# A change to a kernel

A Trainium2 kernel in raw Bass. Each change is traced through the code before it is run; then its result is given, and at the end why.

## The inputs

From the reference program:

~~~python
D_MODEL = 1024
BATCH = 1
SEQ = 512
DEPTH = 2
GRID_W = 64
CTX_LEN = 256
N_EVEN = (DEPTH + 1) // 2
N_ODD = DEPTH // 2
EPS = 1e-6
NEG_INF = -1e30
ROPE_THETA = 10000.0
BLOCK = 128
HG_WIDTH = D_MODEL // 2
HG_HEAD_DIM = 128
HG_HEADS = HG_WIDTH // HG_HEAD_DIM
HG_CHUNK = 64
SW_HEAD_DIM = 64
SW_Q_HEADS = (D_MODEL // 2) // SW_HEAD_DIM
SW_KV_HEADS = 2
WINDOW = 128
AB_CUTS = [HG_WIDTH, 2 * HG_WIDTH, 3 * HG_WIDTH, 4 * HG_WIDTH, 5 * HG_WIDTH,
           5 * HG_WIDTH + SW_Q_HEADS * SW_HEAD_DIM,
           5 * HG_WIDTH + (SW_Q_HEADS + SW_KV_HEADS) * SW_HEAD_DIM]
AB_IN = 5 * HG_WIDTH + (SW_Q_HEADS + 2 * SW_KV_HEADS) * SW_HEAD_DIM
AB_MIX = HG_WIDTH + SW_Q_HEADS * SW_HEAD_DIM
GA_HEAD_DIM = 128
GA_Q_HEADS = D_MODEL // GA_HEAD_DIM
GA_KV_HEADS = 2
GA_CUTS = [GA_Q_HEADS * GA_HEAD_DIM, (GA_Q_HEADS + GA_KV_HEADS) * GA_HEAD_DIM]
GA_IN = (GA_Q_HEADS + 2 * GA_KV_HEADS) * GA_HEAD_DIM
PEER_HEADS = 8
PEER_N_KEYS = 128
PEER_KEY_DIM = 256
def setup_inputs(seed: int = 0) -> dict:
    key = jax.random.key(seed)
    ks = jax.random.split(key, 24)
    d = D_MODEL
    return {
        'x': _normal(ks[0], (BATCH, SEQ, d), 1.0),
        'c': _normal(ks[1], (BATCH, d), 1.0),
        'ctx': _normal(ks[2], (BATCH, CTX_LEN, d), 1.0),
        'c_ctx': _normal(ks[3], (d,), 1.0),
        'ada_w': _normal(ks[4], (DEPTH, d, 6 * d), 0.5 * d ** -0.5),
        'ada_b': _normal(ks[5], (DEPTH, 6 * d), 0.01),
        'norm_mix_g': 1.0 + _normal(ks[6], (DEPTH, d), 0.05),
        'norm_ffn_g': 1.0 + _normal(ks[7], (DEPTH, d), 0.05),
        'ab_w_in': _normal(ks[8], (N_EVEN, d, AB_IN), d ** -0.5),
        'ab_w_out': _normal(ks[9], (N_EVEN, AB_MIX, d), AB_MIX ** -0.5),
        'hg_lb_logits': _normal(ks[10], (N_EVEN + 1, HG_WIDTH), 1.0),
        'hg_norm_g': 1.0 + _normal(ks[11], (N_EVEN, HG_HEAD_DIM), 0.05),
        'sw_sink': _normal(ks[12], (N_EVEN, SW_Q_HEADS), 0.5),
        'ga_w_in': _normal(ks[13], (N_ODD, d, GA_IN), d ** -0.5),
        'ga_w_out': _normal(ks[14], (N_ODD, GA_Q_HEADS * GA_HEAD_DIM, d), (GA_Q_HEADS * GA_HEAD_DIM) ** -0.5),
        'ga_q_norm_g': 1.0 + _normal(ks[15], (N_ODD, GA_HEAD_DIM), 0.05),
        'ga_k_norm_g': 1.0 + _normal(ks[16], (N_ODD, GA_HEAD_DIM), 0.05),
        'peer_w_q': _normal(ks[17], (DEPTH, d, PEER_HEADS * PEER_KEY_DIM), d ** -0.5),
        'peer_sub_keys': _normal(ks[18], (DEPTH, PEER_HEADS, 2, PEER_N_KEYS, PEER_HALF), PEER_HALF ** -0.5),
        'peer_u': _normal(ks[19], (DEPTH, PEER_N_EXPERTS, d), d ** -0.5),
        'peer_v': _normal(ks[20], (DEPTH, PEER_N_EXPERTS, d), 1.0),
        'final_norm_g': 1.0 + _normal(ks[21], (d,), 0.05),
    }
def setup_inputs(seed=0):
    import zlib
    import numpy as np
    out = dict(_drawn_inputs(seed))
    spreads = {}
    factors = {'sw_sink': 8.0, 'ga_q_norm_g': 8.0, 'ga_k_norm_g': 8.0}
    for name, (base, spread) in spreads.items():
        noise = np.random.default_rng([zlib.crc32(name.encode()), seed]).standard_normal(out[name].shape)
        drawn = base * np.exp(spread * noise) if base else spread * noise
        out[name] = jnp.asarray(drawn.astype(out[name].dtype))
    for name, factor in factors.items():
        out[name] = (out[name] * factor).astype(out[name].dtype)
    return out
~~~

## The kernel

This version passes the check below. Parts that the changes do not touch are left out, as marked.

~~~python
from contextlib import ExitStack
import numpy as np
import concourse.bass as bass
from concourse import mybir
P = 128
D = 1024
DC = D // P
NX, NCTX = 512, 256
T = NX + NCTX
NT = T // P
NTX = NX // P
EPS = 1e-6
# ... lines 13 to 23 left out
KEYS = 128
EXPERTS = KEYS * KEYS
PH = 8
TOPK = 16
PICKS = PH * TOPK
# ... lines 29 to 43 left out
class Core:
# ... lines 45 to 48 left out
    def opener(self, ctx, phase):
# ... lines 50 to 56 left out
        def sb(name, shape, dt=F32):
            return ctx.enter_context(nc.sbuf_tensor(f"{phase}_{name}", shape, dt))
        def ps(name, shape, dt=F32):
            return ctx.enter_context(nc.psum_tensor(f"{phase}_{name}", shape, dt))
# ... lines 61 to 71 left out
def wait_plain(engine, sem, value, passed):
    engine.wait_ge(sem, value)
    if not isinstance(value, int):
        engine.sem_inc(passed, 1)
# ... lines 76 to 81 left out
MOD_GROUPS = 6 * D // MOD_GC
MOD_FIRST = 2 * D // MOD_GC
MOD_EARLY = [(0, g) for g in range(MOD_FIRST)]
MOD_LATE = [(0, g) for g in range(MOD_FIRST, MOD_GROUPS)] + [(1, g) for g in range(MOD_GROUPS)]
def add_bias(core, layer, lo, hi, sums):
    bias = core.vecs[:, V_BIAS + 48 * layer + lo:V_BIAS + 48 * layer + hi]
    return core.nc.vector.tensor_tensor(core.modc[:, layer, :, lo:hi].rearrange("p k m -> p m k"),
                                        sums.rearrange("p (m k) -> p m k", k=2),
                                        bias.unsqueeze(2).to_broadcast([P, hi - lo, 2]), ALU.add)
def apply_gain(core, layer, part):
    gain = (V_GMIX if part == 1 else V_GFFN) + 8 * layer
    for kind in range(2):
        v = core.modc[:, layer, kind, part * 8:part * 8 + 8]
        last = core.nc.vector.scalar_tensor_tensor(out=v, in0=v, scalar=1.0, in1=core.vecs[:, gain:gain + 8],
                                                   op0=ALU.add, op1=ALU.mult)
    return last
class Modulation:
# ... lines 99 to 112 left out
    def load(self, sp):
        for n, (layer, g) in enumerate(self.groups):
# ... lines 115 to 117 left out
            src = self.core.dram["ada_w"][layer].rearrange("(c p) n -> p c n", p=P)
            sp.dma_start(self.w[:, n % self.RING], src[:, :, g * MOD_GC:(g + 1) * MOD_GC]).then_inc(
# ... lines 120 to 158 left out
def modulation(core):
    nc = core.nc
    with ExitStack() as ctx:
        sb, ps, sem = core.opener(ctx, "mod")
# ... lines 163 to 166 left out
        square = sb("square", [P, D])
# ... lines 168 to 187 left out
        def _(act):
            for i in range(NT):
                src = core.dram["x"][i * P:(i + 1) * P, :] if i < NTX else core.dram["ctx"][(i - NTX) * P:(i - NTX + 1) * P, :]
                act.dma_start(core.h[:, i, :], src).then_inc(s_x[i], 16)
# ... lines 192 to 196 left out
            for i in range(NT):
# ... lines 198 to 202 left out
                nc.scalar.activation(ssq[:, i:i + 1], ssq[:, i:i + 1], ACT.Sqrt, scale=1.0 / D,
                                     bias=core.eps[:]).then_inc(s_std, 1)
        @block.vector
        def _(dve):
# ... lines 207 to 211 left out
            nc.vector.tensor_tensor(core.pairs[:], core.ident[0:4, 0:2], core.ident[0:4, 2:4], ALU.add)
# ... lines 213 to 217 left out
            link(nc.vector.tensor_scalar(t2, t2, 1.0, None, ALU.add))
            link(nc.vector.reciprocal(t2, t2))
            link(nc.vector.tensor_tensor(silu[:].rearrange("p c k -> p (c k)"), t2, core.vecs[:, V_C:V_C + 16],
                                         ALU.mult))
# ... lines 222 to 224 left out
            link(nc.vector.tensor_tensor(lbw[:, 8:12], lbw[:, 0:4], lbw[:, 4:8], ALU.add))
            link(nc.vector.reciprocal(lbw[:, 8:12], lbw[:, 8:12]))
            link(nc.vector.tensor_tensor(core.lb[:, 0:4], lbw[:, 0:4], lbw[:, 8:12], ALU.mult))
            link(nc.vector.tensor_scalar(core.lb[:, 4:8], core.lb[:, 0:4], -1.0, 1.0, ALU.mult, ALU.add))
            count = len(MOD_EARLY)
            for n in range(count + 1):
# ... lines 231 to 235 left out
                if i >= 0:
                    dve.wait_ge(s_std, i + 1)
                    link(nc.vector.reciprocal(ssq[:, i:i + 1], ssq[:, i:i + 1]))
                    link(nc.vector.tensor_scalar(core.h[:, i, :], core.h[:, i, :], ssq[:, i:i + 1], None, ALU.mult))
# ... lines 240 to 242 left out
class LateModulation(Modulation):
    def __init__(self, core, sb, ps, sem):
        super().__init__(core, MOD_LATE, sb, ps, sem)
        self.rows = sb("modrows", [96, 2, P])
        self.s_modc, self.s_turned = sem("modc"), sem("turned")
        self.s_rows, self.s_out = sem("modrows_made"), sem("modrows_out")
    def store(self, sp):
        for layer in range(2):
            sp.wait_ge(self.s_rows, layer + 1)
            sp.dma_start(self.core.dram["modr"][layer].rearrange("k (r q) -> (k r) q", q=P),
                         self.rows[:, layer, :]).then_inc(self.s_out, 16)
# ... lines 254 to 265 left out
        for layer in range(2):
# ... lines 267 to 270 left out
    def move_rows(self, dve):
        dve.wait_ge(self.s_turned, 1)
        for layer in range(2):
            self.core.nc.vector.tensor_copy(self.rows[:, layer, :],
                                            self.bank[0:96, layer * P:(layer + 1) * P]).then_inc(self.s_rows, 1)
def project(core, layer, feat, featT, tokV, ntok_cols, q_tiles, sums=None):
# ... lines 277 to 290 left out
    with ExitStack() as ctx:
        sb, ps, sem = core.opener(ctx, f"proj{layer}")
# ... lines 293 to 298 left out
        if layer == 0:
            aT = tokV[:].rearrange("p i n -> p (i n)")[:, 0:2 * D].rearrange("p (a c t) -> p a c t", a=2, t=P)
        else:
            aT = sb("aT", [P, 2, DC, P])[:]
        xn = featT[:, feat - 3:feat, :].rearrange("p m t -> p (m t)")[:, 0:2 * D].rearrange("p (a d) -> p a d", a=2)
# ... lines 304 to 320 left out
        def evacuate(eng, i):
            kind = 0 if i < NTX else 1
            if i >= 2:
                eng.wait_ge(s_aL, i - 1)
            for g in groups(i):
                eng.wait_ge(s_tr, g + 1)
                for c2 in range(2):
                    c = 2 * (g % 4) + c2
                    last = nc.scalar.activation(aT[:, i % 2, c, :], pt[:, g % 4, c2 * P:(c2 + 1) * P],
                                                ACT.Identity, scale=core.modc[:, layer, kind, 8 + c:9 + c],
                                                bias=core.modc[:, layer, kind, c:c + 1])
# ... lines 332 to 340 left out
        def _(sp):
            values = wtd.rearrange("p (c n) -> p c n", c=DC)
            for n, m in enumerate(order):
                if n >= WR:
                    sp.wait_ge(s_wL, n - WR + 1)
                if m < feat:
                    src = wfd[m].rearrange("p (c n) -> p c n", c=DC)
                else:
                    src = values[:, :, (m - feat) * P:(m - feat + 1) * P]
                sp.dma_start(wf[:, n % WR], src).then_inc(s_wf[n % WR], 16)
# ... lines 351 to 364 left out
        def _(act):
            for i in range(NT):
# ... lines 367 to 374 left out
                nc.scalar.activation(rstd[:, i:i + 1], ssq[:, i:i + 1], ACT.Sqrt, scale=1.0 / D,
# ... lines 376 to 381 left out
            def move_unit(n):
                m = order[n]
                act.wait_ge(s_f, n + 1)
                src = pf[:, n % 2].rearrange("p a n -> p (a n)")[:, 0:width(m)]
# ... lines 386 to 392 left out
                nc.scalar.activation(dst, src, ACT.Copy).then_inc(s_fe[n % 2], 1)
# ... lines 394 to 410 left out
        def _(dve):
# ... lines 412 to 422 left out
            for i in range(NT):
# ... lines 424 to 433 left out
                nc.vector.tensor_scalar(xn[:, i % 2, :], h[:, i, :], rstd[:, i:i + 1], None,
                                        ALU.mult).then_inc(s_xn, 1)
# ... lines 436 to 446 left out
            def gate(m):
                e, r = work[:, 0, m % 2], work[:, 1, m % 2]
                dve.wait_ge(s_exp, m + 1)
                link(nc.vector.tensor_scalar(r, e, 1.0, None, ALU.add))
                link(nc.vector.reciprocal(r, r))
                if is_forget(m):
                    hd = (m - F_FF) % HG_HEADS
                    lb, omlb = core.lb[:, hd:hd + 1], core.lb[:, 4 + hd:5 + hd]
                    link(nc.vector.scalar_tensor_tensor(out=featT[:, m, :], in0=e, scalar=omlb, in1=r,
                                                        op0=ALU.mult, op1=ALU.mult))
                    nc.vector.tensor_scalar(r, r, omlb, lb, ALU.mult, ALU.add).then_inc(s_forget, 1)
                else:
                    link(nc.vector.tensor_tensor(featT[:, m, :], featT[:, m, :], r, ALU.mult))
            def running_sums(m):
                if m in forgets:
                    dve.wait_ge(s_logf, forgets.index(m) + 1)
                    for s in range(NT):
                        last = nc.vector.tensor_tensor_scan(sums[:, m - F_FF, s, 1:P + 1], core.ones[:],
                                                            work[:, 1, m % 2, s * P:(s + 1) * P], 0.0,
                                                            ALU.mult, ALU.add)
# ... lines 467 to 470 left out
            for n, m in enumerate(order):
                high_weights(n + 2)
                if m < GATED:
                    bound(m)
                    gate(m)
# ... lines 476 to 518 left out
def hgrn(core, featT, tokV, C):
# ... lines 520 to 526 left out
    with ExitStack() as ctx:
        sb, ps, sem = core.opener(ctx, "hgrn")
# ... lines 529 to 544 left out
        S = {n: sem(n) for n in names}
# ... lines 546 to 653 left out
        def _(dve):
# ... lines 655 to 666 left out
            def scale_ends(hd):
# ... lines 668 to 670 left out
                nc.vector.tensor_tensor(qe[:, hb], qe[:, hb], q, ALU.mult)
                nc.vector.tensor_tensor(ke[:], ke[:], featT[:, F_FF + hd:F_FB + hd + 1:HG_HEADS, :], ALU.mult).then_inc(S["kqe"], 1)
            def carry_states(hd):
                hb = hd % 2
                for b in range(NB):
# ... lines 676 to 679 left out
                    else:
                        dve.wait_ge(S["state"], hd * NB + b)
                        ins = nc.vector.scalar_tensor_tensor(
                            out=state[:, hb, r, n + 1, :], in0=state[:, hb, r, n, :],
                            scalar=decay[:, hb, r, ORDER[r][n]:ORDER[r][n] + 1],
                            in1=pKV[:, b % 4, :], op0=ALU.mult, op1=ALU.add)
                    ins.then_inc(S["state"], 1)
            def scale_levels(hd, u, levels):
                q = featT[:, F_Q + hd, u * UW:(u + 1) * UW]
                for l in levels:
# ... lines 690 to 692 left out
                    nc.vector.tensor_tensor(kq[:, u, 1, l, :], kq[:, u, 1, l, :], q, ALU.mult)
                    nc.vector.tensor_tensor(left, left, halves(keys(hd, FORWARD), u, m)[0], ALU.mult)
                    nc.vector.tensor_tensor(right, right, halves(keys(hd, BACKWARD), u, m)[1],
                                            ALU.mult).then_inc(S["kq"], 1)
            def mask_pairs(n):
# ... lines 698 to 700 left out
                nc.vector.tensor_tensor(pm[:, n % 2], pP[:, n % 2], mask[:], ALU.mult).then_inc(S["pm"], 1)
# ... lines 702 to 727 left out
            for hd in range(HG_HEADS):
# ... lines 729 to 731 left out
                link(nc.vector.scalar_tensor_tensor(out=o, in0=o, scalar=core.vecs[:, V_HGN:V_HGN + 1], in1=std,
                                                    op0=ALU.mult, op1=ALU.mult))
                link(nc.vector.tensor_tensor(o, o, featT[:, F_G + hd, :], ALU.mult))
# ... lines 735 to 807 left out
def attention(core, layer, featT, tokV):
# ... lines 809 to 815 left out
    NBLK = NT if windowed else NTX
    CTX_TILES = [4, 5]
    LATE_FROM = 2
    def key_tiles(b):
        if not windowed:
            return CTX_TILES + list(range(NTX))
        if b >= NTX:
            return CTX_TILES
        return CTX_TILES + [k for k in (b - 1, b, b + 1) if 0 <= k < NTX]
# ... lines 825 to 841 left out
    with ExitStack() as ctx:
        sb, ps, sem = core.opener(ctx, f"att{layer}")
# ... lines 844 to 867 left out
        S = {n: sem(n) for n in names}
# ... lines 869 to 872 left out
        def _(sp):
# ... lines 874 to 878 left out
            if windowed:
                late.load(sp)
                sp.dma_start(core.h[:, 0:NTX, :], core.dram["x"].rearrange("(i p) d -> p i d", p=P)).then_inc(S["ahead"], 16)
                sp.dma_start(core.h[:, NTX:NT, :], core.dram["ctx"].rearrange("(i p) d -> p i d", p=P)).then_inc(S["ahead"], 16)
# ... lines 883 to 888 left out
        def _(pool):
            pool.wait_ge(S["const"], 64)
            for n, m in enumerate(rot_tiles):
# ... lines 892 to 895 left out
                nc.gpsimd.tensor_tensor(xc[:, n % 2, :], featT[:, m, 0:NX], cos[:], ALU.mult).then_inc(S["cos"], 1)
# ... lines 897 to 956 left out
        def _(dve):
            link = linker(dve, S["link"])
            link(nc.vector.tensor_scalar(nsink[:], core.vecs[:, V_SINK:V_SINK + HEADS], -1.0, None, ALU.mult))
            dve.wait_ge(S["const"], 64)
            def normalise(n):
# ... lines 962 to 966 left out
                nc.vector.scalar_tensor_tensor(out=x, in0=x, scalar=core.vecs[:, gain:gain + 1],
                                               in1=inv[:, n, 0:w], op0=ALU.mult,
                                               op1=ALU.mult).then_inc(S["normed"], 1)
            def rotate(n):
                m = rot_tiles[n]
                dve.wait_ge(S["rot"], n + 1)
                link(nc.vector.tensor_tensor(xs[:, n % 2, :], pX[:, 512 * (n % 2):512 * (n % 2) + 512], sin[:], ALU.mult))
                dve.wait_ge(S["cos"], n + 1)
                nc.vector.tensor_tensor(featT[:, m, 0:NX], xs[:, n % 2, :], xc[:, n % 2, :],
                                        ALU.add).then_inc(S["ready"], 1)
# ... lines 977 to 987 left out
            def maxima(n):
# ... lines 989 to 992 left out
                if windowed:
                    ins = nc.vector.tensor_scalar(negmax[:, n % 16:n % 16 + 1], mx[:, n % 2:n % 2 + 1], -scale,
                                                  nsink[:, pos:pos + 1], ALU.mult, ALU.min)
                else:
                    ins = nc.vector.tensor_scalar(negmax[:, n % 16:n % 16 + 1], mx[:, n % 2:n % 2 + 1], -scale,
                                                  None, ALU.mult)
# ... lines 999 to 1006 left out
            def divide(b):
                dve.wait_ge(S["PV"], (b + 1) * HEADS)
                rs = rowsum[:, b % 2, :]
                if windowed:
                    dve.wait_ge(S["es"], (b + 1) * HEADS)
                    link(nc.vector.tensor_tensor(rs, rs, esink[:, b % 2, :], ALU.add))
# ... lines 1013 to 1015 left out
                nc.vector.tensor_tensor(otok[:].rearrange("p (h d) -> p h d", d=dh),
                                        pO[:].rearrange("p (h d) -> p h d", d=dh),
                                        rs.unsqueeze(2).to_broadcast([P, HEADS, dh]), ALU.mult).then_inc(S["norm"], 1)
# ... lines 1019 to 1036 left out
        def _(pe):
# ... lines 1038 to 1060 left out
            def scores(n):
# ... lines 1062 to 1066 left out
                for at, k, w in runs(keys):
                    masked = [(j, 0 if keys[j] == b - 1 else 1) for j in range(at, at + w)
                              if windowed and b < NTX and k < NTX and keys[j] != b]
# ... lines 1070 to 1079 left out
                if n >= 1:
                    pe.wait_ge(S["evA"], n)
                    if wide_before[n]:
                        pe.wait_ge(S["evB"], wide_before[n])
                if b > 1 or (b == 1 and jobs[n][1] > 0):
                    pe.wait_ge(S["OTe"], b if jobs[n][1] > 0 else b - 1)
                for j in range(len(key_tiles(b))):
                    last = nc.tensor.transpose(pX[:, j * P:(j + 1) * P], p[:, n % 2, j * P:(j + 1) * P], core.ident[:])
                last.then_inc(S["T"], 1)
            def values(n):
                b, pos = jobs[n]
                _, _, _, cols = head(pos)
                pe.wait_ge(S["evA"], n + 1)
                if wide[n]:
                    pe.wait_ge(S["evB"], wide_before[n + 1])
                if b > 0 and pos == 0:
                    pe.wait_ge(S["norm"], b)
                keys = key_tiles(b)
                for j, k in enumerate(keys):
                    last = nc.tensor.matmul(pO[:, pos * dh:(pos + 1) * dh], pT[:, n % 2, j * P:(j + 1) * P],
                                            tokV[:, k, cols], start=(j == 0), stop=(j == len(keys) - 1))
                last.then_inc(S["PV"], 1)
            def turn_block(b, n):
                pe.wait_ge(S["norm"], b + 1)
                pe.wait_ge(S["evA"], n)
                if wide_before[n]:
                    pe.wait_ge(S["evB"], wide_before[n])
                for j in range(HEADS * dh // P):
                    last = nc.tensor.transpose(pX[:, j * P:(j + 1) * P], otok[:, j * P:(j + 1) * P], core.ident[:])
                last.then_inc(S["OT"], 1)
            scores(0)
            scores(1)
            for n, (b, pos) in enumerate(jobs):
                turn_weights(n)
                if n + 2 < len(jobs):
                    scores(n + 2)
                values(n)
                if pos == 0 and b > 0:
                    turn_block(b - 1, n + 1)
                if windowed and 0 <= n - LATE_FROM < len(MOD_LATE):
                    late.multiply(pe, n - LATE_FROM)
                if windowed and 0 <= n - LATE_FROM - 1 < len(MOD_LATE):
                    late.turn(pe, n - LATE_FROM - 1)
                if windowed and n == LATE_FROM + len(MOD_LATE) + 1:
                    late.turn_rows(pe)
            turn_block(NBLK - 1, len(jobs))
def features(core, count):
    return core.ring[:, 0:count * T].rearrange("p (m t) -> p m t", t=T)
def out_weights(core, layer, f):
    if layer == 0:
        at = F_FB * T + f * D if f < 6 else F_Q * T + (f - 6) * D
    else:
        at = FEAT1 * T + f * D
    return core.ring[:, at:at + D]
def mix_gate(core, layer, kind):
    if layer == 0:
        at = (F_Q * T + 2 * D, F_SK * T)[kind]
    else:
        at = 8 * T
    return core.ring[:, at:at + D]
def peer(core, layer):
    nc = core.nc
    tiles = NT if layer == 0 else NTX
    GROUP = 2
    DIAGS = 4
    EARLY = 4
# ... lines 1146 to 1153 stand in the diff
        sb, ps, sem = core.opener(ctx, f"peer{layer}")
        h = core.h
        wq = sb("wq", [P, DC, 2 * PH * P])
        skT = sb("skT", [P, 2 * PH, KEYS])
        ring = core.ring[:].rearrange("p (r d) -> p r d", r=RING)
        f_cur = sb("f_cur", [P, D])
# ... lines 1160 to 1167 stand in the diff
        topi = sb("topi", [P, 2 * PH, TOPK], U32)
        topf = sb("topf", [P, 2 * PH, TOPK])
        best = sb("best", [P, PH, TOPK])
        besti = sb("besti", [P, PICKS], U32)
        low = sb("low", [P, PICKS], U32)
        lowf = sb("lowf", [P, PICKS])
        highf = sb("highf", [P, PICKS])
        pick1 = sb("pick1", [P, PICKS])
        idx_next = sb("idx_next", [P, PICKS], U32)
        idx_cur = sb("idx_cur", [P, PICKS], U32)
        gate_next = sb("gate_next", [P, PH, TOPK])
        gate_cur = sb("gate_cur", [P, PICKS])
        gsum = sb("gsum", [P, PH])
        dots = sb("dots", [P, PICKS])
        acts = sb("acts", [P, PICKS])
        std = sb("std", [P, 2])
        iota = sb("iota", [P, 32])
        acc = ps("acc", [P, D])
        acc2 = ps("acc2", [P, D])
        stage = ps("stage", [P, 4, 512])
        names = ("w", "iota", "rows", "gate", "ssq", "std", "fn", "tr", "fT", "q", "qT", "s", "sc", "rt", "gsub", "gexp",
                 "routed", "idxA", "idxB", "free", "dot", "gelu", "diag", "accfree", "cur", "h",
                 "passed_pool", "passed_dve", "mixgate", "mixed", "gated", "added", "group")
        S = {n: sem(n) for n in names}
        landed = [sem(f"landed{i}") for i in range(RING)]
        block = ctx.enter_context(nc.Block())
        modr = core.dram["modr"]
        NEG = -3.0e38
        @block.sync
        def _(sp):
            sp.dma_start(iota[:], core.dram["consts"][:, C_IOTA:C_IOTA + 32]).then_inc(S["iota"], 16)
            def modulation_rows(tile):
# ... lines 1200 to 1216 stand in the diff
            modulation_rows(0)
            sp.dma_start(skT[:], core.dram[f"skT{layer}"].rearrange("m d n -> d m n")).then_inc(S["w"], 16)
            src = core.dram[f"wq{layer}"].rearrange("(c p) n -> p c n", p=P)
            for c in range(DC):
                sp.dma_start(wq[:, c, :], src[:, c, :]).then_inc(S["w"], 16)
            for tile in range(tiles):
                if tile + 1 < tiles:
                    modulation_rows(tile + 1)
                gate_rows(tile)
        @block.gpsimd
        def _(pool):
            def copy_half(tile, half):
                lo = 64 * half
                wait_plain(pool, S["routed"], tile + 1, S["passed_pool"])
                nc.gpsimd.tensor_copy(idx_cur[:, lo:lo + 64], idx_next[:, lo:lo + 64]).then_inc(
                    S["idxB" if half else "idxA"], 1)
            def gathers(tile, last):
                for k in range(PICKS):
                    if k == 0:
                        wait_plain(pool, S["idxA"], tile + 1, S["passed_pool"])
                    if k == 16:
                        copy_half(tile, 1)
                    if k == 64:
                        wait_plain(pool, S["idxB"], tile + 1, S["passed_pool"])
                    if k == 112 and not last:
                        copy_half(tile + 1, 0)
                    wait_plain(pool, S["free"], tile * PICKS + (k + 1), S["passed_pool"])
                    nc.gpsimd.indirect_dma_start(
                        ring[:, k % RING, :], None, core.dram[f"uv{layer}"],
                        bass.IndirectOffsetOnAxis(ap=idx_cur[:, k:k + 1], axis=0)).then_inc(landed[k % RING], 16)
            copy_half(0, 0)
            with pool.Fori(0, tiles - 1) as tile:
                gathers(tile, False)
            gathers(tiles - 1, True)
        @block.scalar
        def _(act):
            def root(tile):
                act.wait_ge(S["ssq"], tile + 1)
                nc.scalar.activation(std[:, 1:2], std[:, 0:1], ACT.Sqrt, scale=1.0 / D,
                                     bias=core.eps[:]).then_inc(S["std"], 1)
            def move_f(tile):
                act.wait_ge(S["tr"], tile + 1)
                nc.scalar.activation(rows[:, 0, :], stage[:, 0:2].rearrange("p a n -> p (a n)"),
# ... lines 1260 to 1266 stand in the diff
                nc.scalar.activation(sc[:, 4 * j:4 * j + 4, :].rearrange("p m t -> p (m t)"), stage[:, j % 2, :],
                                     ACT.Copy).then_inc(S["sc"], 1)
            def gate_exp(tile):
                act.wait_ge(S["gsub"], tile + 1)
                nc.scalar.activation(gate_next[:], gate_next[:], ACT.Exp).then_inc(S["gexp"], 1)
            def experts(tile, route):
                for k in range(PICKS):
                    if route:
                        if k == 6:
                            root(tile + 1)
                        if k == 20:
                            move_f(tile + 1)
                        if k in MOVE_Q:
                            move_q(tile + 1, MOVE_Q.index(k))
                        if k in MOVE_SCORES:
                            move_scores(tile + 1, MOVE_SCORES.index(k))
                        if k == 94:
                            gate_exp(tile + 1)
                    if k % GROUP == GROUP - 1:
                        g = k - GROUP + 1
                        act.wait_ge(S["dot"], tile * PICKS + (k + 1))
                        nc.scalar.activation(acts[:, g:k + 1], dots[:, g:k + 1], ACT.Gelu).then_inc(S["gelu"], 1)
            root(0)
            move_f(0)
            for j in range(5):
                if j < 4:
                    move_q(0, j)
                if j > 0:
                    move_scores(0, j - 1)
            gate_exp(0)
            with act.Fori(0, tiles - 1) as tile:
                experts(tile, True)
            experts(tiles - 1, False)
        @block.vector
        def _(dve):
            STEPS = 24
            def linker_of(tile):
                count = [0]
                def link(ins):
                    count[0] += 1
                    ins.then_inc(S["rt"], 1)
                    wait_plain(dve, S["rt"], tile * STEPS + count[0], S["passed_dve"])
                return link, count
            def dyn(x, tile):
                return x[:, tile, :] if isinstance(tile, int) else x[:, bass.ds(tile, 1), :].rearrange("p a d -> p (a d)")
            def squares(tile, link):
                if not isinstance(tile, int):
                    dve.wait_ge(S["tr"], tile)
                    dve.wait_ge(S["h"], tile)
                nc.vector.scalar_tensor_tensor(out=f_next[:], in0=dyn(h, tile), scalar=1.0, in1=dyn(h, tile),
                                               op0=ALU.mult, op1=ALU.mult, accum_out=std[:, 0:1]).then_inc(S["ssq"], 1)
            def normalise(tile, link):
                wait_plain(dve, S["std"], tile + 1, S["passed_dve"])
# ... lines 1320 to 1327 stand in the diff
                return last
            def scores_of(m):
                return sc[:, m, :]
            def search_keys(tile, link, step):
                if step == 0:
                    wait_plain(dve, S["sc"], tile * 4 + 4, S["passed_dve"])
                    link(best8(lambda m: top[:, m, 0:8], scores_of, 2 * PH))
                if step == 1:
                    for m in range(2 * PH):
                        last = nc.vector.max_index(topi[:, m, 0:8], top[:, m, 0:8], sc[:, m, :])
                    link(last)
                if step == 2:
                    for m in range(2 * PH):
                        last = nc.vector.match_replace(sc[:, m, :], top[:, m, 0:8], sc[:, m, :], NEG)
                    link(last)
                if step == 3:
                    link(best8(lambda m: top[:, m, 8:16], scores_of, 2 * PH))
                if step == 4:
                    for m in range(2 * PH):
                        last = nc.vector.max_index(topi[:, m, 8:16], top[:, m, 8:16], sc[:, m, :])
                    link(last)
                    nc.vector.tensor_copy(topf[:], topi[:])
            def search_group(j, link):
                heads = range(4 * j, 4 * j + 4)
                dve.wait_ge(S["sc"], j + 1)
                for half in range(2):
                    found = slice(8 * half, 8 * half + 8)
                    for m in heads:
                        last = nc.vector.max(top[:, m, found], sc[:, m, :])
                    link(last)
                    for m in heads:
                        last = nc.vector.max_index(topi[:, m, found], top[:, m, found], sc[:, m, :])
                    link(last)
                    if half == 0:
                        for m in heads:
                            last = nc.vector.match_replace(sc[:, m, :], top[:, m, found], sc[:, m, :], NEG)
                        link(last)
            cand = sc[:].rearrange("p m n -> p (m n)").rearrange("p (h n) -> p h n", n=TOPK * TOPK)
            by_head = top[:].rearrange("p (h s) k -> p h s k", s=2)
            fkeys = topf[:].rearrange("p (h s) k -> p h s k", s=2)
            def search_candidates(tile, link, step):
                if step == 0:
                    link(nc.vector.tensor_tensor(
                        cand.rearrange("p h (a b) -> p h a b", b=TOPK),
                        by_head[:, :, 0, :].unsqueeze(3).to_broadcast([P, PH, TOPK, TOPK]),
                        by_head[:, :, 1, :].unsqueeze(2).to_broadcast([P, PH, TOPK, TOPK]), ALU.add))
                if step == 1:
                    link(best8(lambda m: best[:, m, 0:8], lambda m: cand[:, m, :], PH))
                if step == 2:
                    for m in range(PH):
                        last = nc.vector.max_index(besti[:, m * TOPK:m * TOPK + 8], best[:, m, 0:8], cand[:, m, :])
                    link(last)
                if step == 3:
                    for m in range(PH):
                        last = nc.vector.match_replace(cand[:, m, :], best[:, m, 0:8], cand[:, m, :], NEG)
                    link(last)
                if step == 4:
                    link(best8(lambda m: best[:, m, 8:16], lambda m: cand[:, m, :], PH))
                if step == 5:
                    for m in range(PH):
                        last = nc.vector.max_index(besti[:, m * TOPK + 8:m * TOPK + 16], best[:, m, 8:16],
                                                   cand[:, m, :])
                    link(last)
            def softmax_in(tile):
                nc.vector.tensor_tensor(gate_next[:], best[:], best[:, :, 0:1].to_broadcast([P, PH, TOPK]),
                                        ALU.subtract).then_inc(S["gsub"], 1)
            def decode(tile, link, step):
# ... lines 1395 to 1401 left out
                if step > 0:
                    side, part = divmod(step - 1, 3)
                    which = (highf, lowf)[side]
                    code = iota[:, 16 * side:16 * side + 16]
                if step > 0 and part == 0:
                    link(nc.vector.tensor_tensor(onehot, which[:].unsqueeze(2).to_broadcast([P, PICKS, TOPK]),
                                                 code.unsqueeze(1).to_broadcast([P, PICKS, TOPK]), ALU.is_equal))
                if step > 0 and part == 1:
                    link(nc.vector.tensor_tensor(byh, byh, fkeys[:, :, side, :].unsqueeze(2).to_broadcast(
                        [P, PH, TOPK, TOPK]), ALU.mult))
                if step > 0 and part == 2:
                    link(nc.vector.tensor_reduce((pick1, lowf)[side][:], onehot, AX, ALU.add))
            def finish_routing(tile, link, count):
# ... lines 1415 to 1417 left out
                link(nc.vector.tensor_reduce(gsum[:], gate_next[:], AX, ALU.add))
# ... lines 1419 to 1421 left out
                nc.vector.tensor_tensor(gate_next[:], gate_next[:],
                                        gsum[:].unsqueeze(2).to_broadcast([P, PH, TOPK]), ALU.mult)
                nc.vector.scalar_tensor_tensor(out=idx_next[:], in0=pick1[:], scalar=float(KEYS), in1=lowf[:],
                                               op0=ALU.mult, op1=ALU.add).then_inc(S["routed"], 1)
            def take_over(tile):
# ... lines 1427 to 1430 left out
                nc.vector.tensor_copy(f_cur[:], f_next[:])
                nc.vector.tensor_copy(gate_cur[:], gate_next[:].rearrange("p h k -> p (h k)")).then_inc(S["cur"], 1)
            def diagonals(tile, g):
# ... lines 1434 to 1436 left out
                for j in range(GROUP):
                    k = g * GROUP + j
                    last = nc.vector.tensor_scalar(diag[:, g % DIAGS, j, :], core.ident[:], acts[:, k:k + 1],
                                                   gate_cur[:, k:k + 1], ALU.mult, ALU.mult)
                last.then_inc(S["diag"], 1)
            def end_tile(tile):
                dve.wait_ge(S["free"], tile * PICKS + (PICKS + RING))
                dve.wait_ge(S["gate"], tile * 16 + 16)
                nc.vector.tensor_tensor(f_next[:], acc[:], gate_row, ALU.mult).then_inc(S["accfree"], 1)
                dve.wait_ge(S["accfree"], tile + 2)
                nc.vector.tensor_tensor(dyn(h, tile), dyn(h, tile), f_next[:], ALU.add).then_inc(S["h"], 1)
            def dot(tile, k):
                dve.wait_ge(landed[k % RING], tile * (PICKS // RING * 16) + 16 * (k // RING + 1))
                slot = ring[:, k % RING, 0:D]
                nc.vector.tensor_tensor_reduce(slot, slot, f_cur[:], 1.0, 0.0, ALU.mult, ALU.add,
# ... lines 1452 to 1484 left out
                    take_over(tile + 1)
                    first_dots(tile + 1)
                end_tile(tile)
            gated = diag[:].rearrange("p a g n -> p (a g n)")
            def add_mixed(i):
                dve.wait_ge(S["mixed"], i + 1)
                if i > 0:
                    dve.wait_ge(S["added"], i)
                nc.vector.tensor_tensor(gated, (acc, acc2)[i % 2][:], mix_gate(core, layer, 0 if i < NTX else 1),
                                        ALU.mult).then_inc(S["gated"], 1)
                dve.wait_ge(S["gated"], i + 1)
                nc.vector.tensor_tensor(h[:, i, :], h[:, i, :], gated, ALU.add).then_inc(S["added"], 1)
            dve.wait_ge(S["iota"], 16)
            dve.wait_ge(S["mixgate"], 16 * kinds)
            link, count = linker_of(0)
            add_mixed(0)
            dve.wait_ge(S["added"], 1)
            squares(0, link)
            normalise(0, link)
            for i in range(1, MIXED_FIRST):
                add_mixed(i)
            left = list(range(MIXED_FIRST, tiles))
            link_group = linker(dve, S["group"])
            for j in range(4):
                search_group(j, link_group)
            nc.vector.tensor_copy(topf[:], topi[:])
            dve.sem_inc(S["rt"], 5)
            count[0] += 5
            for step in range(6):
                search_candidates(0, link, step)
                if step in (2, 4):
                    add_mixed(left.pop(0))
            softmax_in(0)
            for step in range(len(DECODE)):
                decode(0, link, step)
            finish_routing(0, link, count)
            for i in left:
                add_mixed(i)
            dve.wait_ge(S["added"], tiles)
            dve.sem_inc(S["accfree"], 1)
            dve.sem_inc(S["free"], RING)
            dve.sem_inc(S["h"], 1)
            take_over(0)
            first_dots(0)
            with dve.Fori(0, tiles - 1) as tile:
                experts(tile, True)
            experts(tiles - 1, False)
        @block.tensor
        def _(pe):
            def turn_f(tile):
                pe.wait_ge(S["fn"], tile + 1)
                for c in range(DC):
                    last = nc.tensor.transpose(stage[:, c // 4, (c % 4) * P:(c % 4 + 1) * P],
                                               f_next[:, c * P:(c + 1) * P], core.ident[:])
                last.then_inc(S["tr"], 1)
            def queries(tile, m):
                if m == 0:
                    pe.wait_ge(S["fT"], tile + 1)
                if m % 4 == 0 and m >= 8:
                    pe.wait_ge(S["qT"], tile * 4 + (m // 4 - 1))
                for c in range(DC):
                    last = nc.tensor.matmul(stage[:, 2 + (m // 4) % 2, (m % 4) * P:(m % 4 + 1) * P],
                                            wq[:, c, m * P:(m + 1) * P], fT[:, c, :], start=(c == 0), stop=(c == DC - 1))
                if m % 4 == 3:
                    last.then_inc(S["q"], 1)
            def key_scores(tile, j):
                pe.wait_ge(S["qT"], tile * 4 + (j + 1))
# ... lines 1552 to 1558 stand in the diff
                pe.wait_ge(S["accfree"], tile + 1)
                for k in range(PICKS):
                    if route:
                        if k == 14:
                            turn_f(tile + 1)
                        if 18 <= k < 50 and k % 2 == 0:
                            queries(tile + 1, (k - 18) // 2)
                        if k in KEY_SCORES:
                            key_scores(tile + 1, KEY_SCORES.index(k))
                    if k % GROUP == 0:
                        pe.wait_ge(S["diag"], tile * (PICKS // GROUP) + (k // GROUP + 1))
                    for half in range(2):
                        last = nc.tensor.matmul(acc[:, half * 512:half * 512 + 512], diag[:, (k // GROUP) % DIAGS, k % GROUP, :],
                                                ring[:, k % RING, D + half * 512:D + half * 512 + 512],
                                                start=(k == 0), stop=(k == PICKS - 1))
                    last.then_inc(S["free"], 1)
            def mixed_out(i):
                if i >= 2:
                    pe.wait_ge(S["gated"], i - 1)
                for half in range(2):
                    for f, m in enumerate(mixed):
                        last = nc.tensor.matmul((acc, acc2)[i % 2][:, half * 512:half * 512 + 512],
                                                core.ring[:, m * T + i * P:m * T + (i + 1) * P],
                                                out_weights(core, layer, f)[:, half * 512:half * 512 + 512],
                                                start=(f == 0), stop=(f == DC - 1))
                last.then_inc(S["mixed"], 1)
            for i in range(MIXED_FIRST):
                mixed_out(i)
            turn_f(0)
            pe.wait_ge(S["w"], 16 * (1 + DC))
            for j in range(5):
                if j < 4:
                    for m in range(4 * j, 4 * j + 4):
                        queries(0, m)
                if j > 0:
                    key_scores(0, j - 1)
            for i in range(MIXED_FIRST, tiles):
                mixed_out(i)
            with pe.Fori(0, tiles - 1) as tile:
                experts(tile, True)
            experts(tiles - 1, False)
def final_norm(core):
    nc = core.nc
    with ExitStack() as ctx:
        sb, ps, sem = core.opener(ctx, "fin")
        gain = sb("gain", [P, D])
        out = sb("out", [P, NTX, D])
        ssq = sb("ssq", [P, NTX])
        s_gain, s_ssq, s_std, s_link, s_y, s_out = (sem(n) for n in ("gain", "ssq", "std", "link", "y", "out"))
        block = ctx.enter_context(nc.Block())
        @block.sync
        def _(sp):
            sp.dma_start(gain[:], core.dram["final_g"].partition_broadcast(P)).then_inc(s_gain, 16)
            dst = core.dram["out"].rearrange("(i p) d -> p i d", p=P)
            for i in range(NTX):
                sp.wait_ge(s_y, i + 1)
                sp.dma_start(dst[:, i, :], out[:, i, :]).then_inc(s_out, 16)
            sp.wait_ge(s_out, 16 * NTX)
        @block.scalar
        def _(act):
            for i in range(NTX):
                nc.scalar.activation(out[:, i, :], core.h[:, i, :], ACT.Square,
                                     accum_out=ssq[:, i:i + 1]).then_inc(s_ssq, 1)
            act.wait_ge(s_ssq, NTX)
            nc.scalar.activation(ssq[:], ssq[:], ACT.Sqrt, scale=1.0 / D, bias=core.eps[:]).then_inc(s_std, 1)
        @block.vector
        def _(dve):
# ... lines 1626 to 1629 left out
            for i in range(NTX):
                nc.vector.scalar_tensor_tensor(out=out[:, i, :], in0=core.h[:, i, :], scalar=ssq[:, i:i + 1],
                                               in1=gain[:], op0=ALU.mult, op1=ALU.mult).then_inc(s_y, 1)
PHASES = ("mod", "proj0", "hgrn", "att0", "peer0", "proj1", "att1", "peer1", "fin")
def trunk(nc, dram, phases=PHASES):
    core = Core(nc, dram)
    with ExitStack() as ctx:
        def keep(name, shape):
            return ctx.enter_context(nc.sbuf_tensor(name, shape, F32))
        core.h = keep("h", [P, NT, D])
# ... lines 1640 to 1644 left out
        core.ring = keep("ring", [P, RING * 2 * D])
# ... lines 1646 to 1704 left out
def laid_out(i):
# ... lines 1706 to 1722 left out
    a["wf0"] = feat.reshape(DC, P, FEAT0, P).transpose(2, 1, 0, 3).reshape(FEAT0, P, D)
# ... lines 1724 to 1726 left out
    a["wf1"] = w[:, 0:10 * P].reshape(DC, P, FEAT1, P).transpose(2, 1, 0, 3).reshape(FEAT1, P, D)
# ... lines 1728 to 1731 left out
    for l in range(2):
        a[f"wq{l}"] = i["peer_w_q"][l]
        a[f"skT{l}"] = i["peer_sub_keys"][l].reshape(2 * PH, KEYS, P).transpose(0, 2, 1)
# ... lines 1735 to 1738 left out
def build(nc, arrays, phases=PHASES):
    dram = {k: nc.dram_tensor(f"in_{k}", v.shape, mybir.dt.from_np(v.dtype), kind="ExternalInput").ap()
            for k, v in arrays.items()}
    dram["out"] = nc.dram_tensor("out_y", (NX, D), F32, kind="ExternalOutput").ap()
    dram["modr"] = nc.dram_tensor("modr", (2, 2, 6 * D), F32, kind="Internal").ap()
    trunk(nc, dram, phases)
def kernel(**inputs):
# ... lines 1746 to 1751 left out
    return r.results[0]["out_y"].reshape(1, NX, D)
~~~

## The check

Each version is built for the chip and then run in the instruction-level simulator with its race detector on. The run must end, and the outputs must be finite and agree with the reference within bounds. A version can fail by a data race, a semaphore race, a deadlock, NaN or inf, wrong values, a read of memory that it has not written, or a refusal by the build. The simulator fills memory that was never written with NaN and refuses most reads of bytes that still belong to an earlier tile.

## Change 1, to the kernel above

~~~diff
--- before.py
+++ after.py
@@ -1146,8 +1146,8 @@
     mixed = [F_FF, F_FF + 1, F_FF + 2, F_FF + 3, F_SQ, F_SQ + 1, F_SQ + 2, F_SQ + 3] if layer == 0 else list(range(8))
     kinds = 2 if layer == 0 else 1
     MOVE_Q = (30, 38, 46, 54)
-    KEY_SCORES = (50, 52, 56, 58)
-    MOVE_SCORES = (56, 58, 62, 64)
+    KEY_SCORES = (36, 44, 52, 58)
+    MOVE_SCORES = (44, 52, 60, 64)
     MIXED_FIRST = 2 if layer == 0 else 1
     DECODE = (89, 90, 92, 93, 95, 97, 98)
     with ExitStack() as ctx:
@@ -1160,8 +1160,10 @@
         f_next = sb("f_next", [P, D])
         rows = sb("rows", [P, 2, D])
         fT = rows[:, 0, :].rearrange("p (c t) -> p c t", t=P)
-        gate_row = rows[:, 1, :]
-        qT = sb("qT", [P, 2 * PH, P])
+        gate = sb("gate", [P, D])
+        gate_row = gate[:]
+        shift_row, gain_row = rows[:, 0, :], rows[:, 1, :]
+        qT = sb("qT", [P, 2, 4, P])
         sc = sb("sc", [P, 2 * PH, KEYS])
         diag = sb("diag", [P, DIAGS, GROUP, P])
         top = sb("top", [P, 2 * PH, TOPK])
@@ -1200,17 +1202,24 @@
                 kind = 0 if tile < NTX else 1
                 if tile > 0:
                     sp.wait_ge(S["q"], 4 * tile)
-                    if tile > 1:
-                        sp.wait_ge(S["accfree"], tile)
-                for part in range(2):
-                    src = modr[layer, kind, (3 + part) * D:(4 + part) * D]
-                    sp.dma_start(rows[:, part, :], src.partition_broadcast(P)).then_inc(S["rows"], 16)
+                src = modr[layer, kind, 3 * D:4 * D]
+                sp.dma_start(shift_row, src.partition_broadcast(P)).then_inc(S["rows"], 16)
+                if tile in (0, NTX):
+                    if tile > 0:
+                        sp.wait_ge(S["fn"], tile)
+                    src = modr[layer, kind, 4 * D:5 * D]
+                    sp.dma_start(gain_row, src.partition_broadcast(P)).then_inc(S["rows"], 16)
+                else:
+                    sp.sem_inc(S["rows"], 16)
             def gate_rows(tile):
                 kind = 0 if tile < NTX else 1
-                if tile:
-                    sp.wait_ge(S["accfree"], tile + 1)
-                sp.wait_ge(S["fn"], min(tile + 2, tiles))
-                sp.dma_start(gate_row, modr[layer, kind, 5 * D:6 * D].partition_broadcast(P)).then_inc(S["gate"], 16)
+                if tile in (0, NTX):
+                    if tile > 0:
+                        sp.wait_ge(S["accfree"], tile + 1)
+                    src = modr[layer, kind, 5 * D:6 * D]
+                    sp.dma_start(gate_row, src.partition_broadcast(P)).then_inc(S["gate"], 16)
+                else:
+                    sp.sem_inc(S["gate"], 16)
             for kind in range(kinds):
                 sp.dma_start(mix_gate(core, layer, kind), modr[layer, kind, 2 * D:3 * D].partition_broadcast(P)).then_inc(
                     S["mixgate"], 16)
@@ -1260,7 +1269,9 @@
                                      ACT.Copy).then_inc(S["fT"], 1)
             def move_q(tile, j):
                 act.wait_ge(S["q"], tile * 4 + (j + 1))
-                nc.scalar.activation(qT[:, 4 * j:4 * j + 4, :].rearrange("p m t -> p (m t)"), stage[:, 2 + j % 2, :],
+                if j >= 2:
+                    act.wait_ge(S["s"], tile * 4 + (j - 1))
+                nc.scalar.activation(qT[:, j % 2].rearrange("p m t -> p (m t)"), stage[:, 2 + j % 2, :],
                                      ACT.Copy).then_inc(S["qT"], 1)
             def move_scores(tile, j):
                 act.wait_ge(S["s"], tile * 4 + (j + 1))
@@ -1320,8 +1331,8 @@
                 link(nc.vector.reciprocal(std[:, 1:2], std[:, 1:2]))
                 dve.wait_ge(S["rows"], tile * 32 + 32)
                 link(nc.vector.scalar_tensor_tensor(out=f_next[:], in0=dyn(h, tile), scalar=std[:, 1:2],
-                                                    in1=rows[:, 1, :], op0=ALU.mult, op1=ALU.mult))
-                nc.vector.tensor_tensor(f_next[:], f_next[:], rows[:, 0, :], ALU.add).then_inc(S["fn"], 1)
+                                                    in1=gain_row, op0=ALU.mult, op1=ALU.mult))
+                nc.vector.tensor_tensor(f_next[:], f_next[:], shift_row, ALU.add).then_inc(S["fn"], 1)
             def best8(dst, src, count):
                 for m in range(count):
                     last = nc.vector.max(dst(m), src(m))
@@ -1552,7 +1563,7 @@
                 if j >= 2:
                     pe.wait_ge(S["sc"], tile * 4 + (j - 1))
                 for m in range(4 * j, 4 * j + 4):
-                    last = nc.tensor.matmul(stage[:, j % 2, (m % 4) * P:(m % 4 + 1) * P], qT[:, m, :], skT[:, m, :],
+                    last = nc.tensor.matmul(stage[:, j % 2, (m % 4) * P:(m % 4 + 1) * P], qT[:, j % 2, m % 4, :], skT[:, m, :],
                                             start=True, stop=True)
                 last.then_inc(S["s"], 1)
             def experts(tile, route):
~~~

### Trace

1. The diff, hunk by hunk.
 - `KEY_SCORES` and `MOVE_SCORES` move to earlier picks; PSUM `stage` banks 0 and 1, `sc`, semaphores `s`, `sc`.
 - `gate` becomes its own [P, D] buffer; `rows` keeps shift (half 0, shared with `fT`) and gain (half 1); `qT` shrinks to [P, 2, 4, P].
 - `modulation_rows`: the accfree wait goes; gain is loaded at tiles 0 and 4 only, else `sp.sem_inc(S["rows"], 16)`.
 - `gate_rows`: the fn wait goes; DMA at tiles 0 and 4 only, else `sp.sem_inc(S["gate"], 16)` with no wait.
 - `move_q`: new wait on `s` for j >= 2, destination `qT[:, j % 2]`.
 - `normalise`: renamed operands. `key_scores`: the stationary slice is `qT[:, j % 2, m % 4, :]`.

2. Space. `gate` adds 1024 x 4 = 4096 bytes per partition. `qT` goes from 16 x 128 x 4 = 8192 to 2 x 4 x 128 x 4 = 4096. The net change is zero. Operands stay fp32 in SBUF, and the matmul writes the same `stage` slices, so shapes are legal.

3. Does the two-slot `qT` get overwritten while PE reads it? `move_q(2)` writes slot 0, last read by `key_scores(0)`; it waits `s >= 4*tile + 1`, which is that pass. `move_q(3)` waits 4*tile + 2, which is `key_scores(1)`. For the next tile, `move_q(0)` and `move_q(1)` have no such wait, but ACT executed `move_scores(3)` before, with `s >= 4*tile + 4`, so all four passes had ended. Closed.

4. Does the new pick schedule deadlock? Prologue on PE: queries 0-3, 4-7, `key_scores(0)` (qT 1), queries 8-11 (qT 1), `key_scores(1)` (qT 2), queries 12-15 (qT 2), `key_scores(2)` (qT 3, sc 1), `key_scores(3)`. ACT: move_q 0, move_q 1, move_scores 0 (s 1), move_q 2 (q 3, s 1), move_scores 1, and so on. Every wait points backwards.
 In the loop the last query of each group of four is at PE k = 24, 32, 40, 48; ACT moves at 30, 38, 46, 54. Key scores at PE 36, 44, 52, 58 need those moves; score moves at ACT 44, 52, 60, 64 come 8, 8, 8 and 6 picks after. `move_q(2)` at 46 needs s 1 from PE 36; `move_q(3)` at 54 needs s 2 from PE 44. `key_scores(2)` at 52 needs sc 1 from ACT 44; `key_scores(3)` at 58 needs sc 2 from ACT 52. The smallest ACT-after-PE gap, 6, is also the old one (50 to 56). The DVE loop body is left out, so its exact lag is not shown; nothing printed makes a cycle.

5. PSUM. Can `key_scores(0)`, now at k = 36 among the queries, write bank 0 while ACT still reads f from `stage[:, 0:2]`? It waits qT, which needs `q`, whose queries wait `fT >= tile + 1`, set by `move_f` on completion. Ordered. Queries use banks 2 and 3, so interleaving them with key scores shares no bank. `sc` is written from ACT k = 44 of a tile, after `dot` counts that DVE gives only after the previous tile's routing and `take_over`; this ordering holds on the printed part.

6. Shift and gain. `shift_row` for tile 1 is loaded after `q >= 4`, when PE has read all of `fT` of tile 0. Gain for tile 4 is loaded after `fn >= 4`, meaning `normalise(3)` ended; its gain read is linked before the add that increments fn. The DMA of tile 0 serves tiles 1 to 3.
 Can `rows` be met by a wrong increment? Tile 1: the value is 32, then the DMA adds 16 and `sem_inc` adds 16; the wait is for 64, so both are needed. Tile 2's increments follow `q >= 8`, which follows fn 2, which follows that wait. Closed by the `q` wait.

7. Does `gate` have the same closure? The consumer is `end_tile`: `dve.wait_ge(S["gate"], tile * 16 + 16)`, then a read of `gate_row`. First trips of SP:
 - tile 0: `modulation_rows(1)` waits q 4; `gate_rows(0)` issues the gate DMA, which adds 16 when it lands.
 - tile 1: `modulation_rows(2)` waits q 8. The queries of tile 1 run in PE's `experts(0, True)`, k = 18 to 48, well before `end_tile(0)`. Then `gate_rows(1)` does `sp.sem_inc(S["gate"], 16)` with no wait on accfree or gate.
 So `end_tile(0)` waits for 16, while two sources of 16 exist: the DMA of tile 0 and the bare increment for tile 1. Does anything order the DMA's landing before that increment? SP never waits on `gate`; `q` concerns PE and the shift/fT half. As the Trainium skill states on DMA completion, only the full count on the completion semaphore says the data has landed, and other increments filling the same count let a wait pass early. The old line `sp.wait_ge(S["accfree"], tile + 1)` held tile 1's increment until `end_tile(0)` had passed its wait; it now stands only under `if tile in (0, NTX)`. The suspicion stands.

8. Last trips, layer 0. Before tile 4 the count is 64. `gate_rows(4)` waits accfree 5 (the initial 1 plus `end_tile(0)` to `end_tile(3)`), so overwriting the old gate row is safe. It issues the DMA, and with tile 5 there is no `modulation_rows(6)`; `gate_rows(5)` increments at once. The count can read 80 with the DMA still in flight, and `end_tile(4)` waits exactly 80. In time, 128 gathers stand between, so the data would probably have landed and values would probably be right; but no semaphore proves it. Layer 1 (tiles 0 to 3) repeats the tile 0 case.

9. Deadlock on SP: `modulation_rows(5)` waits q 20, reached in `experts(3)`, before `gate_rows(4)` waits for `end_tile(3)`; `end_tile(3)` needs gate 64, already given by tile 3's increment. No cycle.

10. Weighing. The `qT` slots, PSUM banks, row buffers and space close. The one fault is the `gate` semaphore: `end_tile(0)`'s wait for 16 can be met by the DMA's 16 or by the unordered `sem_inc` for tile 1, on the first tile of the first `peer`, and again at tile 4. The unproven read of `gate_row` against the DMA write is its consequence and would be a data race by the same lines, but the ambiguous count is the root and should be reported first. Wrong values are unlikely given the long delay. The forecast is a semaphore race.

Verdict before the run: it fails with a semaphore race (chance of passing: 10 in 100).

### Result

The version failed with a semaphore race.

~~~text
SemaphoreRace: DVE (I-10692) waits for semaphore $103 peer0_gate >= 16, which can be met by SP (I-7433) (incremented it to 16) and also by SP (I-7437) (incremented it to 32): on hardware the wait may pass after either.
~~~

## Trying a fix

Step 7 holds: DVE's `peer0_gate >= 16` is the wait of `end_tile(0)`; SP's increment to 16 is the gate DMA, and the one to 32 is tile 1's bare `sem_inc`. Every later increment must follow the previous `end_tile`, tile 5's included; `rows` needs no mend.

~~~diff
--- before.py
+++ after.py
@@ -1214,7 +1214,7 @@
             def gate_rows(tile):
                 kind = 0 if tile < NTX else 1
+                if tile > 0:
+                    sp.wait_ge(S["accfree"], tile + 1)
                 if tile in (0, NTX):
-                    if tile > 0:
-                        sp.wait_ge(S["accfree"], tile + 1)
                     src = modr[layer, kind, 5 * D:6 * D]
                     sp.dma_start(gate_row, src.partition_broadcast(P)).then_inc(S["gate"], 16)
~~~

For every tile above 0, SP waits for `accfree >= tile + 1`, which the previous `end_tile` raises after its gate wait, so no later increment can meet that wait. SP now reaches `modulation_rows(tile + 2)` only after `end_tile(tile - 1)`, still before `normalise(tile + 2)` needs it, so no cycle appears. No space changes. What remains is a fault hidden behind the first, likely in the moved passes against left-out DVE lines. Chance of passing: 88 in 100.

The patched version passed the check.

The pass confirms step 7, and it shows no fault hidden behind the first, which the forecast above said remained. The patch cures the fault and takes back only the narrowing of the `accfree` wait in `gate_rows`; the later shift loads lose nothing, since their `q` wait already implies it. "Every later increment must follow the previous `end_tile`" is too strong for the bare increments: following the landing of the increments already counted would also do. Tile 4's DMA must still follow the previous `end_tile`, because it overwrites the row that `end_tile` reads. No other printed place needs mending. The patched version was not run on a chip.

## Why change 1 failed

An increment that a wait does not count, but that could fill its count in place of one it counts, is safe only if ordered after the wait or after the increments it counted. Before the change, `sp.wait_ge(S["accfree"], tile + 1)` gave the first order. The Trainium skill's DMA page states the hazard for two DMAs sharing a semaphore; a bare increment fills the count likewise. A chip could multiply by a stale `gate_row`; the long delay makes this improbable (not run).

The trace in hindsight. The forecast before the run was right, and step 7 decided it.

Step 8 has one false phrase, "128 gathers stand between". `take_over(tile + 1)` and `first_dots(tile + 1)` precede `end_tile(tile)`, and the `free` wait lets up to RING gathers of tile 4 issue before `accfree` reaches 5, so fewer than 128 need remain.

Step 8's tile 4 case was not reported, since the failing run named only the wait for 16. In the patched version tile 5's increment waits for `accfree` 6, which `end_tile(4)` raises after its gate wait.

Steps 4 and 5 rest partly on left-out DVE lines. The patched version's pass settles in the simulator the doubts on `qT`, PSUM and deadlock.

To carry over. When a repeated DMA is replaced on some trips by a bare `sem_inc` on the same semaphore, check that the increment is ordered after all the increments that the consumer's wait counts, the DMA's full count among them, or after that wait has passed.
